# A change to a kernel

A Trainium2 kernel in raw Bass. Each change is traced through the code before it is run; then its result is given, and at the end why.

## The inputs

From the reference program:

~~~python
D_MODEL = 1024
BATCH = 1
SEQ = 256
DEPTH = 2
D_MIX = D_MODEL
HG_HEADS = 4
HG_DK = 128
HG_DV = 128
HG_W = HG_HEADS * HG_DV
HG_CHUNK = 64
NSA_HEADS = 8
NSA_KV_HEADS = 2
NSA_DH = 64
NSA_G = NSA_HEADS // NSA_KV_HEADS
NSA_W = NSA_HEADS * NSA_DH
KV_W = NSA_KV_HEADS * NSA_DH
CMP_BLOCK = 32
CMP_STRIDE = 16
CMP_HIDDEN = 128
SLC_BLOCK = 64
SLC_TOPK = 16
SLC_Q_BLOCK = 64
WINDOW = 512
Q_BLOCK = 128
FORCE_SCORE = 1e4
ROPE_THETA = 500000.0
ROPE_DIM = NSA_DH // 4
PLE_DIM = 256
RMS_EPS = 1e-6
IN_SPLITS = (HG_W,) * 5 + (NSA_W,) + (KV_W,) * 6 + (3 * NSA_HEADS, NSA_W)
IN_COLS = 5 * HG_W + NSA_W + 6 * KV_W + 3 * NSA_HEADS + NSA_W
N_EVEN = (DEPTH + 1) // 2
N_ODD = DEPTH // 2
LRU_WIDTH = D_MODEL // 2
LRU_HEADS = 8
LRU_HEAD_DIM = LRU_WIDTH // LRU_HEADS
LRU_CONV = 4
LRU_C = 8.0
LRU_MIN_RAD = 0.9
LRU_MAX_RAD = 0.999
SC_WIDTH = D_MODEL // 2
SC_CONV = 3
EVEN_IN = 2 * LRU_WIDTH + 3 * SC_WIDTH
SGU_WIDTH = D_MODEL // 2
SGU_HEADS = 8
CHUNK = 128
FOX_HEADS = 8
def setup_inputs(seed=0):
    out = dict(first_inputs(seed))
    for name, value in second_inputs(seed + 1).items():
        if name != "x":
            out[name + "_2"] = value
    return out
def setup_inputs(seed=0):
    import zlib
    import numpy as np
    out = dict(_drawn_inputs(seed))
    spreads = {}
    factors = {'hgrn_onorm_g': 4.602,
     'nsa_qnorm_g': 8.0,
     'nsa_knorm_g': 8.0,
     'cmp_pe': 4.902,
     'ple_norm_g': 5.378,
     'lru_ba_2': 8.0,
     'lru_bx_2': 5.257,
     'sgu_norm_2': 5.59,
     'fox_bf_2': 4.945,
     'sgu_b_2': 2.892}
    for name, (base, spread) in spreads.items():
        noise = np.random.default_rng([zlib.crc32(name.encode()), seed]).standard_normal(out[name].shape)
        drawn = base * np.exp(spread * noise) if base else spread * noise
        out[name] = __import__('jax').numpy.asarray(drawn.astype(out[name].dtype))
    for name, factor in factors.items():
        out[name] = (out[name] * factor).astype(out[name].dtype)
    return out
~~~

## The kernel

This version passes the check below. Parts that the changes do not touch are left out, as marked.

~~~python
from contextlib import ExitStack
import numpy as np
import concourse.bass as bass
from concourse import mybir
P = 128
T = 256
NT = T // P
D = 1024
ND = D // P
DEPTH = 2
HALF = 512
NH4 = HALF // P
IN1 = 4376
PLE = 256
FF = 2816
NFF = FF // P
FF_ROUNDS = NFF // 2
# ... lines 18 to 20 left out
SLOTS = 3
# ... lines 22 to 32 left out
def const_table():
    p = np.arange(P)
    parts = [("ident", np.eye(P)), ("ones", np.ones((P, P))),
# ... lines 36 to 99 left out
    def put(key, src, c0, n, split=True):
# ... lines 101 to 116 left out
LOADS, LOAD_NO, SPLIT_NO = panel_plan()
FFN_SLOT = (2, 0, 1)
SPLIT_KEYS = list(SPLIT_NO)
def build(nc, a, out):
    fills = {}
    bank_fills = [0] * 8
    with ExitStack() as ctx:
# ... lines 124 to 130 left out
        ps = [ctx.enter_context(nc.psum_tensor(f"ps{b}", [P, 512], F32)) for b in range(8)]
        psum_full = [sem(f"psum_full{b}") for b in range(8)]
        psum_free = [sem(f"psum_free{b}") for b in range(8)]
        panel_landed = [sem(f"panel_landed{s}") for s in range(SLOTS)]
        high_ready, low_ready = sem("panel_high_ready"), sem("panel_low_ready")
# ... lines 136 to 142 left out
        H = sb("residual", ND * T)
        XH, XL = sb("input_high", ND * T, F32R), sb("input_low", ND * T, F32R)
        SQ = sb("squares", ND * T)
        RAW = sb("panels", SLOTS * PANEL)
# ... lines 147 to 159 left out
        FK = sb("forget_key", 2048)
# ... lines 161 to 175 left out
        PB = sb("probs", 2 * 768)
# ... lines 177 to 197 left out
        h3, xf3, sq3, xh3, xl3 = (v3(t, ND) for t in (H, XF, SQ, XH, XL))
        ident = const("ident")
# ... lines 200 to 225 left out
        def full(eng, name):
            b, k = fills[name]
            eng.wait_ge(psum_full[b], k + 1)
        def free(name):
            return psum_free[fills[name][0]]
        def drained(eng, name):
            b, k = fills[name]
            eng.wait_ge(psum_free[b], k + 1)
        def bank(name):
            return ps[fills[name][0]]
        agenda = {l: [] for l in range(2 * DEPTH)}
        normed_last = {}
# ... lines 238 to 257 left out
        sq_ready = sem("squares_ready")
        rinv_ready = sem("rinv_ready")
        xf_ready, xh_ready = sem("normed_f32_ready"), sem("normed_high_ready")
        xn_ready = sem("normed_ready")
        yf_ready, yh_ready = sem("mixed_f32_ready"), sem("mixed_high_ready")
        gf_ready, gh_ready = sem("ffn_hidden_f32_ready"), sem("ffn_hidden_high_ready")
        h_ready = sem("residual_ready")
# ... lines 265 to 289 left out
        out_copied, out_stored = sem("out_copied"), sem("out_stored")
# ... lines 291 to 293 left out
        ones, head_ones = const("ones"), const("head_ones")
# ... lines 295 to 300 left out
        def _(pe):
            last_done = [None]
            def begin(name, b):
                k = bank_fills[b]
                bank_fills[b] += 1
                fills[name] = (b, k)
                if k > 0:
                    pe.wait_ge(psum_free[b], k)
                return ps[b]
            def done(name, ins):
                order_of[name] = len(order_of)
                ins.then_inc(psum_full[fills[name][0]], 1)
                last_done[0] = name
            next_split = [SLOTS]
            def release(key):
                b, k = fills[last_done[0]]
                freed(key, (psum_full[b], k + 1), order_of[last_done[0]])
# ... lines 318 to 329 left out
            def landed(key):
                n = LOAD_NO[key]
                pe.wait_ge(panel_landed[n % SLOTS], 16 * (n // SLOTS + 1))
            def split(key):
                pe.wait_ge(low_ready, SPLIT_NO[key] + 1)
            def raw_panel(key, nk=ND, n=512):
                return raw[LOAD_NO[key] % SLOTS][:, 0:nk * n].rearrange("p (k n) -> p k n", k=nk)
            def parts(key, nk=ND, n=256):
                s = SPLIT_NO[key] % SLOTS
                return [t[s][:, 0:nk * n].rearrange("p (k n) -> p k n", k=nk) for t in (high_slots, low_slots)]
            def product3(dst, w, x, start, stop, **kw):
# ... lines 341 to 350 stand in the diff
                                   k == 0, k == ND - 1)
                return ins
            def small_chunk(dst, w3, col, x3, nk=ND, m=P):
                for k in range(nk):
                    ins = pe.matmul(dst, w3[:, k, col:col + m], x3[:, k, :], start=(k == 0), stop=(k == nk - 1))
                return ins
            def by_token(dst, w, col, n, tile):
                t = slice(tile * P, (tile + 1) * P)
                for k in range(ND):
# ... lines 360 to 373 stand in the diff
                for h, key in enumerate(keys):
                    split(key)
                    for n in range(NT):
                        ins = by_token(ps[b + n][:, h * T:(h + 1) * T], parts(key), 0, T, n)
                        if h == 1:
                            done(names[n], ins)
                    if h == 0:
                        ins.then_inc(half_done, 1)
                        halves[0] += 1
# ... lines 383 to 395 stand in the diff
            pe.wait_ge(const_landed, 16)
            pe.wait_ge(x_landed, 32)
            for g in range(4):
                begin(f"x{g}", g)
# ... lines 400 to 428 left out
            def values(tag, u, pidx, vals, o, start, close=None):
# ... lines 430 to 432 left out
                for r in range(2):
                    pe.matmul(o[64 * r:64 * r + 64, :], vals(0, r), pt_lo[bb][:, r, :],
                              start=start, stop=True, skip_group_check=True)
                    ins = pe.matmul(o[64 * r:64 * r + 64, P:T], vals(1, r), pt_hi[bb][:, r, :],
# ... lines 437 to 445 stand in the diff
                begin(f"vec{g}", 4 + g)
                for j in range(min(4, NVT - 4 * g)):
                    r = min(P, NVEC - (4 * g + j) * P)
                    ins = pe.transpose(ps[4 + g][:, j * P:j * P + r], vrows[0:r, 4 * g + j, :], ident[0:r, 0:r])
                done(f"vec{g}", ins)
            def noting(l):
                return lambda step: agenda[l].append((len(order_of) - 1, *step))
            nidx, pidx = 0, 0
# ... lines 454 to 464 stand in the diff
                    for m in range(DEPTH):
                        begin(f"p{m}", 1 + m)
                        for k in range(2):
                            for n in range(NT):
                                ins = pe.transpose(ps[1 + m][:, k * T + n * P:k * T + (n + 1) * P],
                                                   ptok[:, m * NT + n, k * P:(k + 1) * P], ident)
                        done(f"p{m}", ins)
                def level(n, g):
                    if n == 0:
                        pe.wait_ge(hg_ready, l + 1)
                        drained(pe, f"hq{g}_{l}")
# ... lines 476 to 665 left out
                for u in range(8):
# ... lines 667 to 675 left out
                    todo(("turned", u))
                    if u == 6:
                        todo(("sigmoids",))
                weigh(7)
                todo(("on",))
# ... lines 681 to 713 stand in the diff
                            drained(pe, f"xa{g}")
                            begin(f"{name}{g}", b[g])
                            for j in range(2):
                                c = 2 * g + j
                                ins = pe.matmul(ps[b[g]][:, j * T:(j + 1) * T], PB[:, w + c * P:w + (c + 1) * P],
                                                FG[:, c * T:(c + 1) * T], start=True, stop=True)
                            done(f"{name}{g}", ins)
# ... lines 721 to 730 stand in the diff
                    release(("ff", L))
                    tokens(["fv0", "fv1"], 5, [("fv0", L), ("fv1", L)])
                    pe.wait_ge(forget_ready, 1)
                    drained(pe, "fq1")
                    drained(pe, "fk1")
                    drained(pe, "fv1")
                    def unit(u):
                        scores("f", u, QR[:, u * T:(u + 1) * T], kz[:, u // 2, :, u % 2, :],
# ... lines 739 to 751 stand in the diff
                        todo((f"sg{g}",))
                    def weigh(u):
                        if u % 2 == 0:
                            begin(f"fo{u // 2}", 1 + u // 2)
# ... lines 756 to 759 left out
                    for u in range(4):
# ... lines 761 to 785 left out
                        turn("f", u, pidx + u)
                        todo(("turned", u))
                        if u == 0:
                            todo(("zg_norm",))
# ... lines 790 to 817 stand in the diff
                    if close:
                        slot = (q0 + 2 + 3 * (FF_ROUNDS - 1)) % SLOTS
                        pe.wait_ge(low_ready, q0 + 3 * FF_ROUNDS)
                    else:
                        pe.wait_ge(low_ready, i * 6 + (q0 + 3 * par + 5))
                    pe.wait_ge(act_ready, 2 * i + (par + 1 + FF_ROUNDS * l))
                    w = [v3(t[slot], 2) for t in (high_slots, low_slots)]
                    for g in range(4):
                        for j in range(2):
                            c = slice((2 * g + j) * P, (2 * g + j + 1) * P)
                            for k in range(2):
                                ins = product3(ps[4 + g][:, j * T:(j + 1) * T], [w[i][:, k, c] for i in range(2)],
                                               (gh3[par][:, k, :], gl3[par][:, k, :]), False, True,
# ... lines 831 to 839 stand in the diff
                    up(0, i)
                    down(1, i - 1)
                    up(1, i)
                    down(0, i)
                up(0, FF_ROUNDS // 2)
# ... lines 845 to 849 left out
                for r in range(FF_ROUNDS):
                    for b, kind in ((0, "gate"), (1, "value")):
                        freed((kind, l, r), (psum_full[b], bank_fills[b]), order_of[last_up])
                down(1, FF_ROUNDS // 2 - 1)
# ... lines 854 to 870 stand in the diff
            steps = [0]
            def link(ins):
                steps[0] += 1
                ins.then_inc(act_step, 1)
                act.wait_ge(act_step, steps[0])
            def f(dst, src, func, **kw):
                return nc.scalar.activation(dst, src, func, **kw)
            def copy_out(name, dst, src):
                full(act, name)
                nc.scalar.copy(dst, src).then_inc(free(name), 1)
            def high_part(n, slot, size=PANEL, when=None, landed=None):
                if landed is None:
                    landed = 16 * (n // SLOTS + 1)
                act.wait_ge(panel_landed[n % SLOTS], landed)
                if when is not None:
                    act.wait_ge(*when)
                nc.scalar.copy(high_slots[slot][:, 0:size], raw[n % SLOTS][:, 0:size]).then_inc(high_ready, 1)
# ... lines 888 to 901 left out
            def input_high(nidx):
                for c in range(ND):
                    act.wait_ge(xf_ready, 8 * nidx + c + 1)
                    nc.scalar.copy(xh3[:, c, :], xf3[:, c, :]).then_inc(xh_ready, 1)
            def mixed_high(m, names, quarters=range(4)):
                for g in quarters:
                    if g < 2:
                        act.wait_ge(yf_ready, 2 * m + g + 1)
                    else:
                        drained(act, names[g - 2])
# ... lines 912 to 920 stand in the diff
                        between(g)
            def norm(nidx):
                full(act, f"ms{nidx}")
                f(RINV[:, :], bank(f"ms{nidx}")[:, 0:T], ACT.Ln, bias=EPSC[:, 0:1],
                  scale=1.0 / D).then_inc(free(f"ms{nidx}"), 1)
                drained(act, f"ms{nidx}")
# ... lines 927 to 929 left out
            def head_rinv(names, dst, width, n):
                for j, name in enumerate(names):
                    full(act, name)
                    w = n // len(names)
                    f(dst[:, j * w:(j + 1) * w], bank(name)[:, 0:w], ACT.Ln, bias=EPSC[:, 0:1],
                      scale=1.0 / width).then_inc(free(name), 1)
                drained(act, names[-1])
                return f(dst, dst, ACT.Exp, scale=-0.5)
            def exps(tag, u, pidx):
                bb = pidx % 2
                act.wait_ge(nmax_ready, pidx + 1)
                if pidx >= 2:
                    act.wait_ge(*turned[pidx - 2])
                for n, x in ((0, "Y"), (1, "X")):
# ... lines 944 to 948 left out
                    ins.then_inc(free(f"{tag}{x}{u}"), 1)
# ... lines 950 to 956 left out
            for tile, r, n, c0, c1, src in vec_dmas[:N_VEC_DMAS // 3]:
                act.dma_start(vrows[r:r + n, tile, c0:c1], src).then_inc(vec_landed, 16)
            turned = {}
            act.wait_ge(eps_ready, 1)
            squares(0, lambda g: drained(act, f"x{g}"))
            split_high(-1, 1)
            for g in range((NVT + 3) // 4):
                n = min(512, NVEC - 512 * g)
                copy_out(f"vec{g}", VC[:, 512 * g:512 * g + n], bank(f"vec{g}")[:, 0:n])
            norm(0)
            split_high(-1)
            act.wait_ge(dve_part, 1)
            f(SPC[:, 8:20], SPC[:, 8:20], ACT.Exp).then_inc(act_part, 1)
# ... lines 970 to 976 stand in the diff
                for g in range(2):
                    full(act, f"hf{g}_{l}")
                    s = slice(g * 512, (g + 1) * 512)
                    f(FG[:, s], bank(f"hf{g}_{l}")[:, :], ACT.Sigmoid)
                    f(KQ[:, s], bank(f"hf{g}_{l}")[:, :], ACT.Sigmoid, scale=-1.0).then_inc(free(f"hf{g}_{l}"), 1)
                    split_after(f"hf{g}_{l}")
# ... lines 983 to 995 left out
                for place, step, *arg in agenda[l]:
                    if step == "copy":
                        name, dst = f"{arg[0]}_{l}", dest[arg[0]]
# ... lines 999 to 1002 left out
                    elif step == "blocks":
# ... lines 1004 to 1010 left out
                        ins.then_inc(free(name), 1)
# ... lines 1012 to 1016 left out
                    elif step == "gates":
# ... lines 1018 to 1021 left out
                        f(gates, src[:, :, P:152], ACT.Exp, scale=-1.0).then_inc(free(name), 1)
# ... lines 1023 to 1029 left out
                    elif step == "k_pad":
# ... lines 1031 to 1037 left out
                        ins.then_inc(free(name), 1)
# ... lines 1039 to 1058 left out
                    elif step == "scores":
                        exps(f"n{l}", arg[0], 8 * l + arg[0])
                    elif step == "turned":
                        turned_copies(f"n{l}", arg[0], 8 * l + arg[0])
                    elif step == "sigmoids":
                        drained(act, f"nz1_{l}")
                        for dst, src in ((FG, HZ), (SG, SG), (VH, NZ)):
# ... lines 1066 to 1072 stand in the diff
                    copy_out(f"pp{g}_{l}", PP[:, g * 512:(g + 1) * 512], bank(f"pp{g}_{l}")[:, :])
                pp_out(0)
                pp_out(1)
                norm(nidx)
# ... lines 1077 to 1079 left out
                split_after(f"wo_{l}_3")
                for g in range(4):
                    name = f"pg{g}_{l}"
                    full(act, name)
# ... lines 1084 to 1093 stand in the diff
                    def first_tap(c, src, dst, w, bias):
                        return f(dst, src, ACT.Identity, scale=w, bias=bias)
                    for g in range(2):
                        full(act, f"xa{g}")
# ... lines 1098 to 1103 left out
                    for g in range(2):
                        full(act, f"ga{g}")
                        f(SG[:, g * 512:(g + 1) * 512], bank(f"ga{g}")[:, :],
                          ACT.Gelu_apprx_tanh).then_inc(free(f"ga{g}"), 1)
                        split_after(f"ga{g}")
                    for name, dst, bias in (("lr", HZ, "lru_ba_2"), ("li", NZ, "lru_bx_2")):
                        for g in range(2):
# ... lines 1111 to 1115 left out
                            ins.then_inc(free(f"{name}{g}"), 1)
# ... lines 1117 to 1144 left out
                else:
                    squares(nidx, lambda g: drained(act, f"down{g}_0"))
# ... lines 1147 to 1149 left out
                    for g in range(2):
                        full(act, f"fq{g}")
                        nc.scalar.mul(QR[:, g * 512:(g + 1) * 512], bank(f"fq{g}")[:, :],
                                      0.125).then_inc(free(f"fq{g}"), 1)
                        split_after(f"fq{g}")
                    for g in range(2):
# ... lines 1156 to 1158 left out
                        nc.scalar.copy(kz[64:128, g, 1, :, :], src[64:128]).then_inc(free(f"fk{g}"), 1)
# ... lines 1160 to 1166 left out
                    for place, step, *arg in agenda[DEPTH + l]:
# ... lines 1168 to 1171 left out
                        elif step == "zg":
                            for n in range(NT):
                                full(act, f"zg{n}")
                                f(QN[:, n * 512:(n + 1) * 512], bank(f"zg{n}")[:, :],
                                  ACT.Gelu_apprx_tanh).then_inc(free(f"zg{n}"), 1)
# ... lines 1177 to 1191 left out
                squares(nidx, lambda g: drained(act, f"wm_{l}_{g}"), lambda g: split_after(f"wm_{l}_{g}"))
# ... lines 1193 to 1195 left out
                up0 = ffn_base[l]
                w0, b0 = VEC_AT["ffn_conv_w_2"] + l * 3 * 2 * NFF, VEC_AT["ffn_conv_b_2"] + l * 2 * NFF
                n0, q0 = LOAD_NO[("gate", l, 0)], SPLIT_NO[("gate", l, 0)]
# ... lines 1199 to 1201 left out
                def rounds(par, i, first=False, last=False):
                    gate, value = 2 * par, 2 * par + 1
# ... lines 1204 to 1212 left out
                    for b in (gate, value):
                        act.wait_ge(psum_full[b], i + (up0[b] + 1))
                    if not (first and l == 0):
                        act.wait_ge(gh_ready, 2 * i + (par - 1) + FF_ROUNDS * l if not first else FF_ROUNDS * l)
# ... lines 1217 to 1227 left out
                    act.wait_ge(psum_free[gate], i + (up0[gate] + 1))
                    f(glu[par][:, 0:2, :], glu[par][:, 0:2, :], ACT.Silu).then_inc(silu_ready, 1)
                    act.wait_ge(gf_ready, 2 * i + (par + 1 + FF_ROUNDS * l))
                    nc.scalar.copy(gh3[par], hidden[par]).then_inc(gh_ready, 1)
                rounds(0, 0, first=True)
                rounds(1, 0, first=True)
                with act.Fori(1, FF_ROUNDS // 2) as i:
                    rounds(0, i)
                    rounds(1, i)
                rounds(0, FF_ROUNDS // 2, last=True)
                next_high[0] = q0 + 3 * FF_ROUNDS
# ... lines 1239 to 1251 stand in the diff
            V = nc.vector
            def step(ins):
                steps[0] += 1
                ins.then_inc(dve_step, 1)
# ... lines 1256 to 1262 left out
            def normed(nidx, gain, g0):
# ... lines 1264 to 1266 left out
                def chunk_low(c):
                    dve.wait_ge(xh_ready, 8 * nidx + c + 1)
                    V.tensor_tensor(xl3[:, c, :], xf3[:, c, :], xh3[:, c, :].bitcast(F32),
                                    ALU.subtract).then_inc(xn_ready, 1)
                for c in range(ND):
                    V.scalar_tensor_tensor(xf3[:, c, :], h3[:, c, :], vec(gain, g0 + c), RINV[:, :],
                                           ALU.mult, ALU.mult).then_inc(xf_ready, 1)
# ... lines 1274 to 1282 left out
            def low_part(n, slot, count, size=PANEL):
                dve.wait_ge(high_ready, count)
                V.tensor_tensor(low_slots[slot][:, 0:size], raw[n % SLOTS][:, 0:size], high_slots[slot][:, 0:size].bitcast(F32),
                                ALU.subtract).then_inc(low_ready, 1)
# ... lines 1287 to 1316 left out
            def add_out(prefix, suffix=""):
                for g in range(4):
# ... lines 1319 to 1321 left out
                    V.tensor_tensor(H[:, s], H[:, s], bank(name)[:, :], ALU.add).then_inc(free(name), 1)
# ... lines 1323 to 1332 left out
            for g in range(4):
                full(dve, f"x{g}")
                V.tensor_copy(H[:, g * 512:(g + 1) * 512], bank(f"x{g}")[:, :]).then_inc(free(f"x{g}"), 1)
# ... lines 1336 to 1359 left out
            for l in range(DEPTH):
# ... lines 1361 to 1363 left out
                for g in range(2):
                    drained(dve, f"hf{g}_{l}")
# ... lines 1366 to 1372 left out
                def level(n, g):
# ... lines 1374 to 1377 left out
                    V.copy_predicated(AD[:, g * 512:(g + 1) * 512].rearrange("p (j t) -> p j t", j=4),
                                      v3(LM, NLVL)[:, n:n + 1, :].to_broadcast([P, 4, P]),
                                      v3(bank(name), 4)).then_inc(free(name), 1)
# ... lines 1381 to 1402 left out
                for place, kind, *arg in agenda[l]:
# ... lines 1404 to 1444 left out
                    elif kind == "hidden":
# ... lines 1446 to 1448 left out
                        V.tensor_tensor(HID[:, :], bank(f"hid_{l}")[:, 0:64], SS[:, 0:64],
                                        ALU.mult).then_inc(free(f"hid_{l}"), 1)
# ... lines 1451 to 1454 left out
                    elif kind == "cmp_kv":
                        full(dve, f"vc_{l}")
                        V.tensor_tensor(v3(VCB, 8), const("head16").unsqueeze(2).to_broadcast([P, 8, 64]),
                                        bank(f"vc_{l}")[:, 0:64].unsqueeze(1).to_broadcast([P, 8, 64]),
                                        ALU.mult).then_inc(free(f"vc_{l}"), 1)
# ... lines 1460 to 1471 left out
                    elif kind == "cmp_softmax":
# ... lines 1473 to 1480 left out
                        V.tensor_tensor(s4, by_tile("cmp_neg"),
                                        bank(name)[:, 0:256].rearrange("p (n h c) -> p n h c", n=NT, h=8),
                                        ALU.add).then_inc(free(name), 1)
# ... lines 1484 to 1511 left out
                    elif kind == "on":
# ... lines 1513 to 1515 left out
                        for g in range(2):
                            name = f"on{g}_{l}"
                            full(dve, name)
                            V.tensor_tensor(Y[:, 1024 + g * 512:1024 + (g + 1) * 512], bank(name)[:, :],
                                            NZ[:, g * 512:(g + 1) * 512], ALU.mult).then_inc(free(name), 1)
# ... lines 1521 to 1526 left out
                for g in range(4):
                    drained(dve, f"pg{g}_{l}")
# ... lines 1529 to 1531 left out
                    V.tensor_tensor(H[:, s], H[:, s], Y[:, s], ALU.add).then_inc(h_ready, 1)
# ... lines 1533 to 1549 left out
            for l in range(DEPTH):
                if l == 0:
# ... lines 1552 to 1566 left out
                    for g in range(2):
                        dve.wait_ge(conv_ready, g + 1)
                        src = bank(f"xa{g}")
                        taps(f"xa{g}", g, lambda j: src[:, j * T:(j + 1) * T], FG, "lru_conv_w_2",
                             4).then_inc(free(f"xa{g}"), 1)
                        split_after(f"xa{g}")
                    for g in range(2):
                        drained(dve, f"ga{g}")
# ... lines 1575 to 1595 left out
                    for g in range(2):
                        drained(dve, f"cp{g}")
                        full(dve, f"vb{g}")
                        V.tensor_tensor(QP[:, g * 512:(g + 1) * 512], bank(f"vb{g}")[:, :],
                                        KQ[:, g * 512:(g + 1) * 512], ALU.mult).then_inc(free(f"vb{g}"), 1)
# ... lines 1601 to 1606 left out
                    for g in range(2):
                        full(dve, f"bp{g}")
                        V.tensor_tensor(Y[:, 1024 + g * 512:1024 + (g + 1) * 512], bank(f"bp{g}")[:, :],
                                        AD[:, g * 512:(g + 1) * 512], ALU.mult).then_inc(free(f"bp{g}"), 1)
# ... lines 1611 to 1615 left out
                else:
# ... lines 1617 to 1622 left out
                    V.tensor_scalar(SC[0:8, :], bank("fl")[0:8, 0:T], BF[0:8, 0:1], None,
                                    ALU.add).then_inc(free("fl"), 1)
# ... lines 1625 to 1638 left out
                    for place, kind, *arg in agenda[DEPTH + l]:
# ... lines 1640 to 1653 left out
                        elif kind == "wt":
                            for g in range(2):
                                full(dve, f"wt{g}")
                                V.tensor_tensor(AD[:, g * 512:(g + 1) * 512].rearrange("p (j t) -> p j t", j=4),
                                                v3(bank(f"wt{g}"), 4),
                                                const("upper").unsqueeze(1).to_broadcast([P, 4, P]),
                                                ALU.mult).then_inc(free(f"wt{g}"), 1)
                        elif kind in ("sg0", "sg1"):
# ... lines 1662 to 1672 left out
                            ins.then_inc(free(kind), 1)
# ... lines 1674 to 1679 left out
                    for g in range(2):
                        full(dve, f"fo{g}")
                        V.tensor_copy(Y[:, 1024 + g * 512:1024 + (g + 1) * 512],
                                      bank(f"fo{g}")[:, :]).then_inc(free(f"fo{g}"), 1)
# ... lines 1684 to 1691 left out
                n0, q0, up0 = LOAD_NO[("gate", l, 0)], SPLIT_NO[("gate", l, 0)], ffn_base[l]
                def ffn_low(kind, par, i):
                    low_part(n0 + 3 * par + 2 + kind, (q0 + FFN_SLOT[kind]) % SLOTS, 6 * i + (q0 + 3 * par + 3 + kind))
                def rounds(par, i, last=False):
# ... lines 1696 to 1701 left out
                    dve.wait_ge(taps_ready, 2 * i + (par + 1 + FF_ROUNDS * l))
                    for back in (1, 2):
                        if back == 2:
                            dve.wait_ge(first_back_done, 2 * i + (par + 1 + FF_ROUNDS * l))
                        for half in range(2):
# ... lines 1707 to 1712 left out
                            if back == 2:
                                ins.then_inc(psum_free[2 * par + half], 1)
# ... lines 1715 to 1718 left out
                    dve.wait_ge(psum_free[2 * par + 1], i + (up0[2 * par + 1] + 1))
                    dve.wait_ge(silu_ready, 2 * i + (par + 1 + FF_ROUNDS * l))
                    V.tensor_tensor(hidden[par], glu[par][:, 0:2, :], glu[par][:, 2:4, :],
                                    ALU.mult).then_inc(gf_ready, 1)
                    dve.wait_ge(gh_ready, 2 * i + (par + 1 + FF_ROUNDS * l))
# ... lines 1724 to 1726 left out
                with dve.Fori(1, FF_ROUNDS // 2) as i:
                    rounds(0, i)
                    rounds(1, i)
                rounds(0, FF_ROUNDS // 2, last=True)
                next_low[0] = q0 + 3 * FF_ROUNDS
# ... lines 1732 to 1737 stand in the diff
                if n >= SLOTS:
                    key = LOADS[n - SLOTS][0]
                    if key in SPLIT_NO:
                        sp.wait_ge(low_ready, SPLIT_NO[key] + 1)
                    else:
                        sp.wait_ge(*panel_free[key])
            def load_panel(n):
# ... lines 1745 to 1748 left out
                if src == "cmp_w1":
                    w, c0 = w[c0], 0
                elif src in ("gate", "value"):
                    c0 = r[0] * T + (FF if src == "value" else 0)
                elif src == "down":
                    w, c0, cols = w[r[0] * T:(r[0] + 1) * T], 0, D
                nk = w.shape[0] // P
                sp.dma_start(raw[n % SLOTS][:, 0:nk * cols].rearrange("p (k n) -> p k n", k=nk),
                             w[:, c0:c0 + cols].rearrange("(k p) n -> p k n", p=P)).then_inc(panel_landed[n % SLOTS], 16)
            xsrc = a["x"][0].rearrange("(n p) d -> p n d", p=P)
            for h in range(NT):
                sp.dma_start(xt[:, h, :], xsrc[:, h, :]).then_inc(x_landed, 16)
            load_panel(0)
            for tile, r, n, c0, c1, src in vec_dmas[N_VEC_DMAS // 3:]:
                sp.dma_start(vrows[r:r + n, tile, c0:c1], src).then_inc(vec_landed, 16)
# ... lines 1764 to 1767 left out
            sp.dma_start(LM[:, :], a["mask_table"]).then_inc(masks_landed, 16)
            sp.dma_start(BF[0:8, 0:1], a["fox_bf_2"].rearrange("a h -> h a")).then_inc(bias_landed, 16)
            def ffn(l):
                n0, q0 = LOAD_NO[("gate", l, 0)], SPLIT_NO[("gate", l, 0)]
                def round_loads(par, i):
                    for kind in range(3):
                        n = n0 + 3 * par + 2 + kind
                        sp.wait_ge(low_ready, 6 * i + (q0 + 3 * par + kind))
# ... lines 1776 to 1781 left out
                        dst = raw[n % SLOTS].rearrange("p (k n) -> p k n", k=ND if kind < 2 else 2)
                        sp.dma_start(dst, src).then_inc(panel_landed[n % SLOTS], 16)
# ... lines 1784 to 1789 left out
            for n, (key, *_) in enumerate(LOADS):
# ... lines 1791 to 1793 left out
                if name == "cmp0":
                    if l > 0:
                        b, k = fills[f"vc_{l - 1}"]
                        sp.wait_ge(psum_full[b], k + 1)
                    for c0, kv in ((0, 0), (64, 0), (P, 1)):
                        sp.dma_start(W2[:, c0:c0 + 64], a["cmp_w2"][l, kv]).then_inc(w2_landed, 16)
                if name == "vb0":
                    sp.wait_ge(bd_zeroed, 1)
                    for at, w in ((0, "lru_wa_2"), (512, "lru_wx_2")):
                        src = a[w][0].rearrange("(c r) i j -> r i c j", r=2)
                        for r in range(2):
                            dst = PB[64 * r:64 * r + 64, at:at + 512].rearrange("p (c m) -> p c m", c=4)
                            sp.dma_start(dst[:, :, 64 * r:64 * r + 64], src[r]).then_inc(bd_landed, 16)
                if name == "fk0":
                    sp.dma_start(PT[:, 0:1024].rearrange("p (h s) -> p h s", h=8),
                                 a["sgu_w_2"][0].rearrange("h t s -> t h s")).then_inc(sgu_landed, 16)
                    for h in range(8):
                        r, c = h % 2, h // 2
                        sp.dma_start(AC[64 * r:64 * r + 64, c * P:(c + 1) * P],
# ... lines 1813 to 1818 stand in the diff
        "mix0_w_out_2", "mix1_norm_2", "mix1_w_in_2", "sgu_norm_2", "sgu_w_2", "sgu_b_2", "fox_bf_2",
        "mix1_w_out_2", "ffn_norm_2", "ffn_up_2", "ffn_conv_w_2", "ffn_conv_b_2", "ffn_down_2", "final_norm_2"]
def kernel(**inputs):
# ... lines 1822 to 1826 left out
    for name, value in [(n, inputs[n]) for n in _INS] + [("const_table", table), ("mask_table", masks)]:
# ... lines 1828 to 1834 left out
~~~

## The check

Each version is built for the chip and then run in the instruction-level simulator with its race detector on. The run must end, and the outputs must be finite and agree with the reference within bounds. A version can fail by a data race, a semaphore race, a deadlock, NaN or inf, wrong values, a read of memory that it has not written, or a refusal by the build. The simulator fills memory that was never written with NaN and refuses most reads of bytes that still belong to an earlier tile. The race detector takes semaphore waits and drains, with what follows from them, as order. Queue order serves between TensorE's matmuls and transposes, except in the row-tile case below; on another engine it does not order a compute instruction's write after an earlier compute instruction's read, whatever the distance. It also counts as data races, when nothing orders them, two engines on one PSUM bank and 32-partition quadrant, reads included; two matmuls from different row tiles of one tiling mode into one bank and quadrant; and two Pool instructions in which different Q7 cores both read or both write the same 16 partitions, the cores being counted from each operand's start partition. A wait on an engine's compute instruction covers its earlier compute instructions. Most reads of SBUF or PSUM bytes last written under another tensor's name are refused, padding included.

## Change 1, to the kernel above

~~~diff
--- before.py
+++ after.py
@@ -341,10 +341,8 @@
                 pe.matmul(dst, w[1], x[0], start=start, stop=False if not kw else True, **kw)
                 pe.matmul(dst, w[0], x[1], start=False, stop=False if not kw else True, **kw)
                 return pe.matmul(dst, w[0], x[0], start=False, stop=stop, **kw)
-            def chunk(dst, w, col, norm=None, mixed=None):
+            def chunk(dst, w, col, mixed=None):
                 for k in range(ND):
-                    if norm is not None:
-                        pe.wait_ge(xn_ready, 8 * norm + k + 1)
                     if mixed is not None:
                         pe.wait_ge(y_ready, 4 * mixed + k // 2 + 1)
                     ins = product3(dst, [t[:, k, col:col + P] for t in w], (xh3[:, k, :], xl3[:, k, :]),
@@ -360,14 +358,30 @@
                     ins = product3(dst, (xh3[:, k, t], xl3[:, k, t]), [part[:, k, col:col + n] for part in w],
                                    k == 0, k == ND - 1)
                 return ins
-            def two_chunks(name, b, key, norm=None, mixed=None):
+            def two_chunks(name, b, key, mixed=None):
                 begin(name, b)
                 split(key)
                 for j in range(2):
-                    ins = chunk(ps[b][:, j * T:(j + 1) * T], parts(key), j * P,
-                                norm=norm if j == 0 else None, mixed=mixed if j == 0 else None)
+                    ins = chunk(ps[b][:, j * T:(j + 1) * T], parts(key), j * P, mixed if j == 0 else None)
                 done(name, ins)
                 release(key)
+            def first_two(names, b, keys, nidx):
+                for i in range(2):
+                    if names:
+                        begin(names[i], b[i])
+                    split(keys[i])
+                for k in range(ND):
+                    pe.wait_ge(xn_ready, 8 * nidx + k + 1)
+                    for i in range(2):
+                        product3(ps[b[i]][:, 0:T], [t[:, k, 0:P] for t in parts(keys[i])],
+                                 (xh3[:, k, :], xl3[:, k, :]), k == 0, k == ND - 1)
+                for i in range(2):
+                    ins = chunk(ps[b[i]][:, T:2 * T], parts(keys[i]), P)
+                    if names:
+                        done(names[i], ins)
+                        release(keys[i])
+                    else:
+                        ins.then_inc(psum_full[b[i]], 1)
             def tokens(names, b, keys):
                 for n in range(NT):
                     begin(names[n], b + n)
@@ -383,13 +397,15 @@
                         freed(key, (half_done, halves[0]), len(order_of) - 1)
                 release(keys[1])
             halves = [0]
-            def norm_sum(nidx, b=0):
-                begin(f"ms{nidx}", b)
-                for c in range(ND):
-                    if c % 2 == 0:
-                        pe.wait_ge(sq_ready, 4 * nidx + c // 2 + 1)
-                    ins = pe.matmul(ps[b][:, 0:T], ones, sq3[:, c, :], start=(c == 0), stop=(c == ND - 1))
-                done(f"ms{nidx}", ins)
+            def norm_sum(nidx, b=0, quarters=range(4)):
+                for g in quarters:
+                    if g == 0:
+                        begin(f"ms{nidx}", b)
+                    pe.wait_ge(sq_ready, 4 * nidx + g + 1)
+                    for c in (2 * g, 2 * g + 1):
+                        ins = pe.matmul(ps[b][:, 0:T], ones, sq3[:, c, :], start=(c == 0), stop=(c == ND - 1))
+                    if g == 3:
+                        done(f"ms{nidx}", ins)
             def product(name, b, n, lhs, rhs):
                 begin(name, b)
                 done(name, pe.matmul(ps[b][:, 0:n], lhs, rhs, start=True, stop=True))
@@ -437,9 +453,11 @@
                                     start=False, stop=True, skip_group_check=True)
                 if close:
                     done(close, ins)
-            def output(tag, l):
+            def output(tag, l, b):
                 for g in range(4):
                     two_chunks(f"{tag}{g}", 3 + g, (f"wo{g}", l), mixed=l if g == 0 else None)
+                    if g > 0:
+                        norm_sum(nidx, b, (g - 1,))
             norm_sum(0)
             pe.wait_ge(vec_landed, 16 * N_VEC_DMAS)
             for g in range((NVT + 3) // 4):
@@ -454,11 +472,10 @@
             for l in range(DEPTH):
                 todo = noting(l)
                 if l > 0:
-                    norm_sum(nidx)
-                for name, b in (("hf", 1), ("hq", 3)):
-                    for g in range(2):
-                        two_chunks(f"{name}{g}_{l}", b + g, (f"{name}{g}", l),
-                                   norm=nidx if (name, g) == ("hf", 0) else None)
+                    norm_sum(nidx, 0, (3,))
+                first_two([f"hf{g}_{l}" for g in range(2)], (1, 2), [(f"hf{g}", l) for g in range(2)], nidx)
+                for g in range(2):
+                    two_chunks(f"hq{g}_{l}", 3 + g, (f"hq{g}", l))
                 tokens([f"hi{n}_{l}" for n in range(NT)], 5, [(f"hi{h}", l) for h in range(2)])
                 if l == 0:
                     pe.wait_ge(p_landed, 16)
@@ -681,33 +698,35 @@
                 pidx += 8
                 normed_last[nidx] = f"nz1_{l}"
                 nidx += 1
-                output(f"wo_{l}_", l)
+                output(f"wo_{l}_", l, 2)
                 landed(("pp", l))
                 for g in range(4):
-                    b = (7, 0, 1, 2)[g]
+                    b = (7, 0, 1, 3)[g]
                     if g == 2:
-                        norm_sum(nidx, b=3)
+                        norm_sum(nidx, 2, (3,))
                     begin(f"pp{g}_{l}", b)
                     for j in range(2):
                         ins = small_chunk(ps[b][:, j * T:(j + 1) * T], raw_panel(("pp", l), 2, 1024),
                                           (2 * g + j) * P, ptr[:, l], nk=2)
                     done(f"pp{g}_{l}", ins)
                 release(("pp", l))
-                for g in range(4):
-                    two_chunks(f"pg{g}_{l}", 4 + g, (f"pg{g}", l), norm=nidx if g == 0 else None)
-                normed_last[nidx] = f"pg3_{l}"
+                first_two([f"pg{g}_{l}" for g in range(2)], (4, 5), [(f"pg{g}", l) for g in range(2)], nidx)
                 nidx += 1
+                for g in (2, 3):
+                    two_chunks(f"pg{g}_{l}", 4 + g, (f"pg{g}", l))
+                    norm_sum(nidx, 0, (0,) if g == 2 else (1, 2))
+                normed_last[nidx - 1] = f"pg3_{l}"
             for l in range(DEPTH):
                 L = DEPTH + l
                 todo = noting(L)
-                norm_sum(nidx)
+                norm_sum(nidx, 0, (3,))
                 if l == 0:
                     def panels(*names):
                         for name, b in names:
                             for g in range(2):
-                                two_chunks(f"{name}{g}", b + g, (f"{name}{g}", L),
-                                           norm=nidx if (name, g) == ("xa", 0) else None)
-                    panels(("xa", 1), ("ga", 5))
+                                two_chunks(f"{name}{g}", b + g, (f"{name}{g}", L))
+                    first_two(["xa0", "xa1"], (1, 2), [("xa0", L), ("xa1", L)], nidx)
+                    panels(("ga", 5))
                     pe.wait_ge(bd_landed, 64)
                     for name, w, b in (("lr", 0, (7, 0)), ("li", 512, (1, 2))):
                         for g in range(2):
@@ -721,10 +740,9 @@
                     panels(("cp", 3), ("vb", 5), ("bp", 1))
                     normed_last[nidx] = "bp1"
                 else:
-                    for name, b in (("fq", 1), ("fk", 3)):
-                        for g in range(2):
-                            two_chunks(f"{name}{g}", b + g, (f"{name}{g}", L),
-                                       norm=nidx if (name, g) == ("fq", 0) else None)
+                    first_two(["fq0", "fq1"], (1, 2), [("fq0", L), ("fq1", L)], nidx)
+                    for g in range(2):
+                        two_chunks(f"fk{g}", 3 + g, (f"fk{g}", L))
                     landed(("ff", L))
                     begin("fl", 7)
                     done("fl", small_chunk(ps[7][0:8, 0:T], raw_panel(("ff", L), ND, 8), 0, xf3, m=8))
@@ -739,13 +757,14 @@
                                UW[0:8, :].rearrange("p (h t) -> p h t", h=8)[:, 2 * u:2 * u + 2, :])
                         todo(("scores", u))
                     def mix_tokens(g):
-                        begin(f"sg{g}", 0)
+                        b = (0, 3)[g]
+                        begin(f"sg{g}", b)
                         for j in range(2):
                             for n in range(NT):
                                 for r in range(2):
                                     hd = 4 * g + 2 * j + r
                                     s = j * T + n * P
-                                    ins = pe.matmul(ps[0][64 * r:64 * r + 64, s:s + P],
+                                    ins = pe.matmul(ps[b][64 * r:64 * r + 64, s:s + P],
                                                     QN[:, n * 512 + hd * 64:n * 512 + (hd + 1) * 64],
                                                     AD[:, hd * P:(hd + 1) * P], start=True, stop=True)
                         done(f"sg{g}", ins)
@@ -790,28 +809,23 @@
                     weigh(3)
                     normed_last[nidx] = "zu1"
                 nidx += 1
-                output(f"wm_{l}_", L)
-                norm_sum(nidx, b=0)
+                output(f"wm_{l}_", L, 0)
+                norm_sum(nidx, 0, (3,))
                 for g in range(4):
                     begin(f"down{g}_{l}", 4 + g)
                     pe.matmul(ps[4 + g][:, :], ZR[:, :], CN[:, 0:512], start=True, stop=True,
                               skip_group_check=True)
                 ffn_base[l] = up0 = [bank_fills[b] for b in range(4)]
                 q0 = SPLIT_NO[("gate", l, 0)]
-                def up(par, i, norm=None):
+                def up(par, i):
                     for half in range(2):
                         b = 2 * par + half
                         pe.wait_ge(psum_free[b], i + up0[b])
-                        if norm is None:
-                            slot = (q0 + FFN_SLOT[half]) % SLOTS
-                            pe.wait_ge(low_ready, i * 6 + (q0 + 3 * par + half))
-                        else:
-                            slot = (q0 + half) % SLOTS
-                            pe.wait_ge(low_ready, q0 + half + 1)
+                        pe.wait_ge(low_ready, i * 6 + (q0 + 3 * par + half))
+                        slot = (q0 + FFN_SLOT[half]) % SLOTS
                         w = [v3(t[slot], ND) for t in (high_slots, low_slots)]
                         for j in range(2):
-                            ins = chunk(ps[b][:, j * T:(j + 1) * T], w, j * P,
-                                        norm=norm if (half, j) == (0, 0) else None)
+                            ins = chunk(ps[b][:, j * T:(j + 1) * T], w, j * P)
                         ins.then_inc(psum_full[b], 1)
                 def down(par, i, close=False):
                     slot = (q0 + FFN_SLOT[2]) % SLOTS
@@ -831,9 +845,15 @@
                                                skip_group_check=True)
                         if close:
                             done(f"down{g}_{l}", ins)
+                            if g == 3:
+                                release(("down", l, FF_ROUNDS - 1))
+                            if g > 1:
+                                norm_sum(nidx + 1, 0, (g - 2,))
                     if not close:
                         ins.then_inc(down_done, 1)
-                up(0, 0, norm=nidx)
+                for b in range(2):
+                    pe.wait_ge(psum_free[b], up0[b])
+                first_two(None, (0, 1), [("gate", l, 0), ("value", l, 0)], nidx)
                 up(1, 0)
                 down(0, 0)
                 with pe.Fori(1, FF_ROUNDS // 2) as i:
@@ -854,17 +874,17 @@
                 for r in range(FF_ROUNDS - 1):
                     freed(("down", l, r), (down_done, (FF_ROUNDS - 1) * (l + 1)), order_of[last_up])
                 down(0, FF_ROUNDS // 2, close=True)
-                release(("down", l, FF_ROUNDS - 1))
                 normed_last[nidx] = last_up
                 nidx += 1
-            norm_sum(nidx)
-            pe.wait_ge(xf_ready, 8 * nidx + 8)
+                norm_sum(nidx, 0, (2,))
+            norm_sum(nidx, 0, (3,))
             for g in range(4):
-                n, c0 = g // 2, 4 * (g % 2)
-                begin(f"out{g}", (1, 2, 3, 4)[g])
+                n, c0 = g % 2, 4 * (g // 2)
+                begin(f"out{g}", 1 + g)
                 for j in range(4):
-                    ins = pe.transpose(ps[(1, 2, 3, 4)[g]][:, j * P:(j + 1) * P],
-                                       xf3[:, c0 + j, n * P:(n + 1) * P], ident)
+                    if n == 0:
+                        pe.wait_ge(xf_ready, 8 * nidx + c0 + j + 1)
+                    ins = pe.transpose(ps[1 + g][:, j * P:(j + 1) * P], xf3[:, c0 + j, n * P:(n + 1) * P], ident)
                 done(f"out{g}", ins)
         @block.scalar
         def _(act):
@@ -912,9 +932,10 @@
                     nc.scalar.copy(XH[:, g * 512:(g + 1) * 512], Y[:, g * 512:(g + 1) * 512]).then_inc(yh_ready, 1)
             def log_exp():
                 nc.scalar.preload_act_table_set(LOG_EXP)
-            def squares(nidx, ready, between=None):
-                log_exp()
-                for g in range(4):
+            def squares(nidx, ready, between=None, quarters=range(4)):
+                if 3 in quarters:
+                    log_exp()
+                for g in quarters:
                     ready(g)
                     f(sq3[:, 2 * g:2 * g + 2, :], h3[:, 2 * g:2 * g + 2, :], ACT.Square).then_inc(sq_ready, 1)
                     if between and g < 3:
@@ -970,7 +991,7 @@
             nidx, pidx = 0, 0
             for l in range(DEPTH):
                 if l > 0:
-                    squares(nidx, lambda g: act.wait_ge(h_ready, 4 * l + g - 3))
+                    squares(nidx, lambda g: act.wait_ge(h_ready, 4 * l + g - 3), quarters=(1, 2, 3))
                     norm(nidx)
                     split_after(f"pg3_{l - 1}")
                 nidx += 1
@@ -1066,7 +1087,7 @@
                             f(dst[:, :], src[:, :], ACT.Sigmoid).then_inc(sig_ready, 1)
                     elif step == "on":
                         mixed_high(l, [f"on{g}_{l}" for g in range(2)])
-                    if (step, *arg) != ("copy", "nz1"):
+                    if (step, *arg) not in (("copy", "nz1"), ("turned", 6), ("sigmoids",), ("turned", 7)):
                         split_high(place)
                 squares(nidx, lambda g: drained(act, f"wo_{l}_{g}"), lambda g: split_after(f"wo_{l}_{g}"))
                 def pp_out(g):
@@ -1084,10 +1105,12 @@
                     f(Y[:, g * 512:(g + 1) * 512], bank(name)[:, :], ACT.Sigmoid).then_inc(free(name), 1)
                     if g < 3:
                         split_after(name)
+                    if g == 2:
+                        squares(nidx, lambda g: act.wait_ge(h_ready, 4 * l + g + 1), quarters=(0,))
             pidx = 8 * DEPTH
             for l in range(DEPTH):
                 if l == 0:
-                    squares(nidx, lambda g: act.wait_ge(h_ready, 4 * DEPTH + g - 3))
+                    squares(nidx, lambda g: act.wait_ge(h_ready, 4 * DEPTH + g - 3), quarters=(1, 2, 3))
                     norm(nidx)
                     split_after(f"pg3_{DEPTH - 1}")
                     nidx += 1
@@ -1239,13 +1262,16 @@
                 split_after(f"ffn_up{l}")
             squares(nidx, lambda g: drained(act, f"down{g}_1"))
             norm(nidx)
-            for n in range(NT):
-                for g in range(2):
-                    copy_out(f"out{2 * n + g}", FK[:, n * D + g * 512:n * D + (g + 1) * 512],
-                             bank(f"out{2 * n + g}")[:, :])
-                drained(act, f"out{2 * n + 1}")
-                act.dma_start(out[0, n * P:(n + 1) * P, :], FK[:, n * D:(n + 1) * D]).then_inc(out_stored, 16)
-            act.wait_ge(out_stored, 16 * NT)
+            for g in range(4):
+                if g % 2 == 0:
+                    copy_out(f"out{g}", FK[:, g * 512:(g + 1) * 512], bank(f"out{g}")[:, :])
+            for g in range(4):
+                n, c0 = g % 2, 512 * (g // 2)
+                if n == 0:
+                    drained(act, f"out{g}")
+                    act.dma_start(out[0, n * P:(n + 1) * P, c0:c0 + 512],
+                                  FK[:, g * 512:(g + 1) * 512]).then_inc(out_stored, 16)
+            act.wait_ge(out_stored, 16 * 4)
         @block.vector
         def _(dve):
             steps = [0]
@@ -1732,6 +1758,9 @@
                 split_after(f"ffn_up{l}")
                 add_out(f"down", f"_{l}")
             normed(nidx, "final_norm_2", 0)
+            for g in (1, 3):
+                full(dve, f"out{g}")
+                V.tensor_copy(FK[:, g * 512:(g + 1) * 512], bank(f"out{g}")[:, :]).then_inc(free(f"out{g}"), 1)
         @block.sync
         def _(sp):
             def slot_empty(n):
@@ -1813,6 +1842,10 @@
                                      a["sgu_b_2"][0, h:h + 1, :].to_broadcast([64, P])).then_inc(bt_landed, 16)
                 if name == "value" and r == [0]:
                     ffn(l)
+            for g in (1, 3):
+                drained(sp, f"out{g}")
+                sp.dma_start(out[0, P:2 * P, 512 * (g // 2):512 * (g // 2) + 512],
+                             FK[:, g * 512:(g + 1) * 512]).then_inc(out_stored, 16)
 _INS = ["x", "p", "norm_g", "w_in", "hgrn_lb", "hgrn_onorm_g", "nsa_qnorm_g", "nsa_knorm_g", "cmp_pe", "cmp_w1",
         "cmp_w2", "w_out", "ple_norm_g", "w_pg", "w_pp", "mix0_norm_2", "mix0_w_in_2", "lru_conv_w_2",
         "lru_conv_b_2", "lru_wa_2", "lru_ba_2", "lru_wx_2", "lru_bx_2", "lru_lambda_2", "sconv_w_2", "sconv_b_2",
~~~

### Trace

1. Hunks in order.
- `chunk` and `two_chunks` lose `norm`. `first_two` is added, with two banks interleaved over k under `xn_ready`.
- `norm_sum` takes `quarters`.
- `output` gains a norm bank `b` and runs quarters 0 to 2 after g = 1, 2, 3.
- hf, pg, xa, fq and the first FFN round use `first_two`.
- pp3 moves to bank 3, the pg norm sum to bank 2, and sg1 to bank 3.
- `up` loses its norm branch. The closing `down` releases its panel at g = 3 and runs norm quarters 0 and 1.
- The final transposes are reordered.
- ACT `squares` takes `quarters`; quarter 0 of the norm after pg moves behind pg2. ACT skips `split_high` after turned 6, sigmoids and turned 7.
- The output is copied by ACT (0, 2) and DVE (1, 3), and stored by ACT and SP.

2. Does interleaving in `first_two` break accumulation? At k = 0, `start` clears bits in bank b[0], then in bank b[1]. Those are different banks, so neither clears the other. The Trainium skill's PSUM page says `first_mm` clears bits and not data over the whole bank. The later `chunk(ps[b[i]][:, T:2 * T], ...)` therefore clears bits of a half that is already complete, and nothing adds to that half again. Columns 0:T are formed for k = 0..7 with the last stop at k = 7. The sums are right.

3. Can both splits be had before the first product? Split slots rotate by 3. hf0 and hf1 reuse the slots of pg1 and pg2; xa0 and xa1 do the same. fq0 and fq1 reuse those of the last gate and value. gate0 and value0 reuse those of wm1 and wm2. pg0 and pg1 reuse those of wo1 and wo2. None needs a panel that `first_two` itself frees. For pg1 the raw load is four after wo2's, because pp sits between, so it waits on `low_ready` of wo3 and not on pp. ACT's `split_after` calls for these keys come before or between the squares. No cycle shows there; DVE's matching calls are left out in part.

4. First FFN round. The old slot was `(q0 + half) % SLOTS`, with wait `q0 + half + 1`. `parts(key)` gives `SPLIT_NO % SLOTS`, the same slot, and `split(key)` gives the same count. `psum_free[0]` and `psum_free[1]` are waited at up0[0] and up0[1], and up0 is taken after ms was begun in bank 0. Each bank gets one `psum_full` increment, as `up` gave. up(1, 0) waits q0 + 3 and q0 + 4 on slots 2 and 0 relative to q0, unchanged.

5. Norm quarters in `output`. The ms begins at g = 1 and waits `sq_ready` 4·nidx + 1. ACT makes that after wo_0 is drained, then runs `split_after(wo_0)`. PE at g = 2 waits for quarter 1, which needs wo_1, and at g = 3 for quarter 2, which needs wo_2. Quarter 3 follows wo_3. Each wait points backward on PE. Bank 2 (or bank 0 for wm) is disjoint from 3..6, so the open group is not cleared. In the pp stage pp uses 7, 0, 1, 3 while ms is in 2; quarter 3 closes ms before pp2. ACT does pp_out(0), pp_out(1), norm: no cycle.

6. Norm after pg. ACT after g = 2 waits `h_ready` 4l + 1, and DVE gives it after pg0. PE waits for quarter 0 after pg2 and before pg3; ACT reaches it without pg3. Quarters 1 and 2 follow pg3, and ACT's `quarters=(1, 2, 3)` waits 4l - 2, 4l - 1, 4l with the next l, counts that DVE reaches. SQ quarter 0 is overwritten only after ACT saw the previous ms full. Bank 0's previous fill pp1 is freed by ACT's pp_out(1), and `begin` waits for it. Does a change of XH overlap pg3? RINV needs ms done, which PE issues after pg3, so no.

7. Closing `down`. `nidx + 1` equals the index after the later `nidx += 1`; quarters are 0 at g = 2, 1 at g = 3, then 2, then 3. Squares 0 needs down0 drained and squares 1 needs down1; both are complete by then. `begin` on bank 0 uses `bank_fills[0]`, which the `freed` loop already reads as final before this call. `release` still has down3 as the last done name, since ms is not done until quarter 3.

8. Output. g = 0..3 gives (n, c0) = (0,0), (1,0), (0,4), (1,4). PE waits `xf_ready` at n = 0 for each of the four chunks, and n = 1 reads the same ones. FK columns g·512 go to rows n·P and columns 512·(g//2): 0/0, 128/0, 0/512, 128/512. All four blocks are covered once. DVE and ACT touch different banks (2, 4 against 1, 3) and different FK columns. Old FK readers are PE score products, and also PE's transposes of x, PE's lr and li products and DVE's products on FG, KQ and PP, covered by `full` on a later PE fill, since PE first waits for DVE's `xf_ready`. SP waits `drained` before each store. `out_stored` sums to 64 and ACT waits 64, which only all four stores can meet.

9. sg1 in bank 3. `begin` waits for every earlier fill of bank 3 to be freed. The consumers shown increment `free(kind)`, which follows `fills`. The bank use in `scores` and at lines 756 to 759 and 761 to 785 is left out, so whether bank 3's earlier fill drains without sg1 cannot be seen.

10. Skipped `split_high`. A panel freed just before turned 6 (wo2, if nz1 sits there) now gets its high part later, after the sigmoids, at the step `normalise` 7 and before "on". `mixed_high` waits for DVE's `yf_ready` and for `on` drained. PE needs wo2 only at g = 2 of `output`, later than "on". Does DVE wait for that high part before its "on" step? That would be a cycle if the high part came behind `mixed_high`, but it comes before; DVE's calls in lines 1404 to 1526 are left out. If nz1 was noted earlier, an unskipped step has already split the panel. The printed code shows no such wait.

11. `log_exp` is skipped only for quarter 0 alone; the later call with 3 in `quarters` restores it before Ln. Squares itself is a plain activation; any table load that it needs the compiler places.

12. Weighing. Counts, banks and stores agree in every printed place. The riskiest new access is SQ quarter 0 written behind pg2, closed by ACT's earlier `full(act, f"ms{nidx}")` and the `h_ready` wait. What remains open is a deadlock through deferred high parts or sg1's bank, resting on unseen lines. The forecast is a pass, with deadlock as the chief alternative.

Verdict before the run: it passes the check (chance of passing: 69 in 100).

### Result

The version passed the check.

## Why change 1 passed

A near version deadlocked:

~~~text
DeadlockException: Deadlock detected!
simulate(): machine quiescent with 33 timeline(s) still parked — deadlock:
  core 0 I-10378: parked on SemWait { wait: SyncWait { sync_type: semaphore, id: 120, ant_name: Some("panel_low_ready"), wait_mode: sem_ge_imm, wait_value: Some(29), wait_reg: None }, receive_overhead_ns: 0 }
  core 0 I-10678: parked on SemWait { wait: SyncWait { sync_type: semaphore, id: 96, ant_name: Some("barrier_Pool_Activation_PE_DVE_SP_gather"), wait_mode: sem_ge_imm, wait_value: Some(4), wait_reg: None }, receive_overhead_ns: 8 }
[cut]
~~~

From that version to this one:

~~~diff
--- before.py
+++ after.py
@@ -715,5 +715,5 @@
                 for g in (2, 3):
                     two_chunks(f"pg{g}_{l}", 4 + g, (f"pg{g}", l))
-                    norm_sum(nidx, 0, (0, 1) if g == 2 else (2,))
+                    norm_sum(nidx, 0, (0,) if g == 2 else (1, 2))
                 normed_last[nidx - 1] = f"pg3_{l}"
             for l in range(DEPTH):
@@ -933,7 +933,8 @@
             def log_exp():
                 nc.scalar.preload_act_table_set(LOG_EXP)
-            def squares(nidx, ready, between=None):
-                log_exp()
-                for g in range(4):
+            def squares(nidx, ready, between=None, quarters=range(4)):
+                if 3 in quarters:
+                    log_exp()
+                for g in quarters:
                     ready(g)
                     f(sq3[:, 2 * g:2 * g + 2, :], h3[:, 2 * g:2 * g + 2, :], ACT.Square).then_inc(sq_ready, 1)
@@ -991,5 +992,5 @@
             for l in range(DEPTH):
                 if l > 0:
-                    squares(nidx, lambda g: act.wait_ge(h_ready, 4 * l + g - 3))
+                    squares(nidx, lambda g: act.wait_ge(h_ready, 4 * l + g - 3), quarters=(1, 2, 3))
                     norm(nidx)
                     split_after(f"pg3_{l - 1}")
@@ -1105,8 +1106,10 @@
                     if g < 3:
                         split_after(name)
+                    if g == 2:
+                        squares(nidx, lambda g: act.wait_ge(h_ready, 4 * l + g + 1), quarters=(0,))
             pidx = 8 * DEPTH
             for l in range(DEPTH):
                 if l == 0:
-                    squares(nidx, lambda g: act.wait_ge(h_ready, 4 * DEPTH + g - 3))
+                    squares(nidx, lambda g: act.wait_ge(h_ready, 4 * DEPTH + g - 3), quarters=(1, 2, 3))
                     norm(nidx)
                     split_after(f"pg3_{DEPTH - 1}")
~~~

The tightest place is the new wait inside the `pg` products. After `pg2`, and before it issues `pg3`, TensorE runs `norm_sum(nidx, 0, (0,))`, which waits for `sq_ready` at 4·nidx + 1. ScalarE walks the `pg` names in order, and its next step would be `full(act, name)` on `pg3`. It must therefore square quarter 0 before that wait. The line `if g == 2:` with `quarters=(0,)` does so. Its own wait, `h_ready` at 4l + 1, is met by VectorE once `pg0` is drained. Quarters 1 and 2 are summed after `pg3`, and ScalarE produces them after its `pg3` sigmoid.

The near version summed `(0, 1) if g == 2` but made every square after the loop. TensorE then waited for squares before `pg3`, while ScalarE waited for `pg3` before the squares. The message shows a park on `panel_low_ready` at 29 without naming its engine. That is likely a downstream wait on a panel split that ScalarE never reached. The cycle itself is read from the code. The deciding rule also comes from the code: each engine's stream is in order, so a wait cannot depend on work placed behind it in a cycle.

The trace in hindsight. The forecast was right. Step 6 decided it: "ACT reaches it without pg3" is the exact edge that the near version lacks.

Step 3 is false in "fq0 and fq1 reuse those of the last gate and value". With 11 rounds, the last split panels are gate at q0 + 29, value at q0 + 30, and two downs at q0 + 31 and q0 + 32. If `fq0` follows directly at q0 + 33, the pair reuses the last value and the down before last. Neither waits on the new code, so the conclusion stands.

Steps 9 and 10 rested on left-out lines, as did step 8's "Old FK readers are PE score products". The pass settles the doubts about bank 3 for `sg1` and the skipped `split_high` calls in the simulator. For a chip they are not run.

To carry over. When a reduction over squares is pulled forward between products on one engine, check that the engine producing each quarter issues it before its own wait on the next product. Check quarter by quarter.
